# A change to a kernel

A Trainium2 kernel in raw Bass. Each change is traced through the code before it is run; then its result is given, and at the end why.

## The inputs

From the reference program:

~~~python
D_MODEL = 1024
BATCH = 1
SEQ = 1024
DEPTH = 1
PLE_DIM = 256
EPS = 1e-6
RG_WIDTH = 512
RG_BLOCKS = 8
RG_BLOCK_DIM = RG_WIDTH // RG_BLOCKS
RG_CONV = 4
RG_C = 8.0
FOX_HEADS = 8
FOX_HEAD_DIM = 64
FOX_WIDTH = FOX_HEADS * FOX_HEAD_DIM
FOX_QBLOCK = 128
FOX_F_BIAS = 3.0
ML_HEADS = 4
ML_HEAD_DIM = 128
ML_WIDTH = ML_HEADS * ML_HEAD_DIM
ML_CHUNK = 128
ML_F_BIAS = 3.0
MIX_WIDTH = RG_WIDTH + FOX_WIDTH + ML_WIDTH
IN_SIZES = (RG_WIDTH, RG_WIDTH,
            FOX_WIDTH, FOX_WIDTH, FOX_WIDTH, FOX_HEADS, FOX_WIDTH,
            ML_WIDTH, ML_WIDTH, ML_WIDTH, ML_HEADS, ML_HEADS, ML_WIDTH, ML_WIDTH)
IN_WIDTH = sum(IN_SIZES)
kernel_name = "hybrid_rglru_fox_mlstm_parallel_heads"
_drawn_inputs = setup_inputs
def setup_inputs(seed: int = 0) -> dict:
    key = jax.random.key(seed)
    ks = jax.random.split(key, 20)
    def nrm(k, shape, scale):
        return scale * jax.random.normal(k, shape, jnp.float32)
    u = jax.random.uniform(ks[10], (DEPTH, RG_WIDTH), jnp.float32, minval=0.9, maxval=0.999)
    a0 = u ** (1.0 / RG_C)
    rg_lambda = jnp.log(a0) - jnp.log1p(-a0)
    return {
        "x": nrm(ks[0], (BATCH, SEQ, D_MODEL), 1.0),
        "p": nrm(ks[1], (DEPTH, BATCH, SEQ, PLE_DIM), 1.0),
        "norm_g": 1.0 + nrm(ks[2], (DEPTH, D_MODEL), 0.02),
        "w_in": nrm(ks[3], (DEPTH, D_MODEL, IN_WIDTH), D_MODEL ** -0.5),
        "rg_conv_w": nrm(ks[4], (DEPTH, RG_CONV, RG_WIDTH), RG_CONV ** -0.5),
        "rg_conv_b": nrm(ks[5], (DEPTH, RG_WIDTH), 0.01),
        "rg_wa": nrm(ks[6], (DEPTH, RG_BLOCKS, RG_BLOCK_DIM, RG_BLOCK_DIM), RG_BLOCK_DIM ** -0.5),
        "rg_ba": nrm(ks[7], (DEPTH, RG_WIDTH), 0.01),
        "rg_wx": nrm(ks[8], (DEPTH, RG_BLOCKS, RG_BLOCK_DIM, RG_BLOCK_DIM), RG_BLOCK_DIM ** -0.5),
        "rg_bx": nrm(ks[9], (DEPTH, RG_WIDTH), 0.01),
        "rg_lambda": rg_lambda,
        "fox_b_f": FOX_F_BIAS + nrm(ks[11], (DEPTH, FOX_HEADS), 0.5),
        "fox_q_g": 1.0 + nrm(ks[12], (DEPTH, FOX_HEAD_DIM), 0.02),
        "fox_k_g": 1.0 + nrm(ks[13], (DEPTH, FOX_HEAD_DIM), 0.02),
        "ml_b_i": nrm(ks[14], (DEPTH, ML_HEADS), 0.5),
        "ml_b_f": ML_F_BIAS + nrm(ks[15], (DEPTH, ML_HEADS), 0.5),
        "w_out": nrm(ks[16], (DEPTH, MIX_WIDTH, D_MODEL), (MIX_WIDTH ** -0.5) * ((2 * DEPTH) ** -0.5)),
        "ple_norm_g": 1.0 + nrm(ks[17], (DEPTH, D_MODEL), 0.02),
        "w_ple_gate": nrm(ks[18], (DEPTH, D_MODEL, D_MODEL), D_MODEL ** -0.5),
        "w_ple": nrm(ks[19], (DEPTH, PLE_DIM, D_MODEL), 0.5 * PLE_DIM ** -0.5),
    }
def setup_inputs(seed=0):
    import zlib
    import numpy as np
    out = dict(_drawn_inputs(seed))
    spreads = {}
    factors = {'rg_conv_b': 4.632,
     'rg_ba': 64.0,
     'rg_bx': 64.0,
     'fox_b_f': 25.064,
     'fox_q_g': 8.0,
     'fox_k_g': 8.0,
     'ml_b_f': 21.477,
     'ple_norm_g': 64.0}
    for name, (base, spread) in spreads.items():
        noise = np.random.default_rng([zlib.crc32(name.encode()), seed]).standard_normal(out[name].shape)
        drawn = base * np.exp(spread * noise) if base else spread * noise
        out[name] = __import__('jax').numpy.asarray(drawn.astype(out[name].dtype))
    for name, factor in factors.items():
        out[name] = (out[name] * factor).astype(out[name].dtype)
    return out
~~~

## The kernel

This version passes the check below. Parts that the changes do not touch are left out, as marked.

~~~python
from contextlib import ExitStack
import concourse.bass as bass
from concourse import mybir
ALU = mybir.AluOpType
ACT = mybir.ActivationFunctionType
AX_X = mybir.AxisListType.X
F32 = mybir.dt.float32
FR = mybir.dt.float32r
P = 128
S = 1024
D = 1024
KD = D // P
HALF = 512
SB = S // P
PLE = 256
KP = PLE // P
EPS = 1e-6
KB = 1024
RG_W, FOX_W, ML_W = 512, 512, 512
FOX_H, FOX_D = 8, 64
ML_H = 4
CH = 128
# ... lines 23 to 29 left out
UNIT = {
    None: [],
    "F": [(C_FQ, 0), (C_FK, 1), (C_FV, 0), (C_FG, 1)],
    "M": [(C_MQ, 0), (C_MK, 1), (C_MV, 2), (C_MO, 0), (C_MG, 1)],
    "R": [(C_RX, 0), (C_RG, 1)],
}
# ... lines 36 to 43 stand in the diff
FA, FD = 13, 8
MA, MD = 16, 21
RA, RD = 9, 11
def ngroups(t):
    return sum(i % SB // 4 + 1 for i in range(t))
def uses(kind, turn, b):
    slot = UNIT[kind][b][1]
# ... lines 51 to 56 left out
def hybrid(nc, x, p, norm_g, w_in, conv_w, conv_b, wa, ba, wx, bx, lam, fox_b_f, q_g, k_g, ml_b_i, ml_b_f,
           w_out, ple_g, w_gate, w_ple, out):
    ctx = ExitStack()
    with ctx:
# ... lines 61 to 63 left out
        def at(name, shape, dt, off):
            size = 4
            for n in shape[1:]:
                size *= n
            assert BASE + off + size <= top, (name, off, size)
            return nc.alloc_sbuf_tensor_at(name, shape, dt, offset=BASE + off)
        def sem(name):
            return ctx.enter_context(nc.semaphore(name))
        uh = at("uh", [P, KD, S], FR, 0)
        ul = at("ul", [P, KD, S], FR, 32 * KB)
        W0 = 64 * KB
        wraw = [at(f"wraw{i}", [P, KD, P], F32, W0 + 4 * KB * i) for i in range(3)]
        wh = [at(f"wh{i}", [P, KD, P], FR, W0 + 4 * KB * (3 + i)) for i in range(3)]
# ... lines 77 to 83 stand in the diff
        maskf = at("maskf", [P, P], F32, C + 1024)
        maskr = at("maskr", [P, P], FR, C + 1536)
        headmean = at("headmean", [P, P], F32, C + 2048)
        prm = at("prm", [P, 96], F32, C + 2560)
        gcol = at("gcol", [96, 2], F32, C + 2560 + 384)
        cols = at("cols", [P, NC, 4, 4], F32, C + 3072)
        tri = at("tri", [P, P], F32, C + 3584)
# ... lines 91 to 97 stand in the diff
        wgl = at("wgl", [P, KD, 96], FR, S1 + 4 * KB)
        xb = at("xb", [P, S], F32, Y1)
        ex = at("ex", [P, S], F32, Y1 + 4 * KB)
        lf = at("lf", [P, S], F32, Y1 + 8 * KB)
# ... lines 102 to 113 left out
        ot = at("ot", [P, S], F32, Y2 + 12 * KB)
# ... lines 115 to 137 left out
        clo = [at(f"clo{i}", [P, CV], FR, Y0 + 12 * KB + 544 * (3 + i)) for i in range(2)]
        ti2 = [at(f"ti{i}", [P, CV], F32, Y0 + 12 * KB + 544 * (5 + i)) for i in range(2)]
        xc, tr, ti, tt, l1, l2, tg = [at(n, [P, S], F32, S1 + 4 * KB * i) for i, n in
                                      enumerate(("xc", "tr", "ti", "tt", "l1", "l2", "tg"))]
# ... lines 142 to 158 stand in the diff
        p_s = [ps[1], ps[2]]
        p_t, p_o = ps[3][:, 0:HALF], ps[3][:, HALF:]
        g_dram = nc.dram_tensor("g_scratch", [ML_H, S], F32).ap()
# ... lines 162 to 172 left out
        s_z, s_ze = sem("z_half_done"), sem("z_half_saved")
# ... lines 174 to 187 left out
        s_unit = sem("unit_finished")
# ... lines 189 to 195 left out
        s_ra, s_rd, s_rg, s_rw = sem("rg_act"), sem("rg_dve"), sem("rg_gates"), sem("rg_weights_loaded")
        s_rz = sem("rg_weights_cleared")
        s_oh, s_ow = sem("wo_hi"), sem("wo_split")
# ... lines 199 to 206 stand in the diff
        block = ctx.enter_context(nc.Block())
        def blocks(kind, turn):
            n = len(UNIT[kind])
            return [(FIRST[kind] + n * turn + b, slot, c0 + P * turn) for b, (c0, slot) in enumerate(UNIT[kind])]
        @block.sync
        def _(sp):
            for i in range(SB):
                sp.dma_start(xt[:, i, :], x[0, i * P:(i + 1) * P, :]).then_inc(s_x[i // 4], 16)
            def load_blocks(kind, turn):
                for b, (B, slot, col) in enumerate(blocks(kind, turn)):
                    if not (isinstance(B, int) and B < 3):
                        sp.wait_ge(s_ws, B - 2)
                    sp.dma_start(wraw[slot][:, :, :], w_cols[:, :, bass.ds(col, P)]).then_inc(s_wd[slot], 16)
            for kind in "FMR":
# ... lines 221 to 248 stand in the diff
            g.memset(gcol[:, :], 0.0).then_inc(s_gb0, 1)
            g.memset(ident[:, :], 0.0).then_inc(s_id0, 1)
            g.memset(maskf[:, :], 0.0).then_inc(s_id0, 1)
# ... lines 252 to 283 left out
            def split(kind, turn):
                for b, (B, slot, _) in enumerate(blocks(kind, turn)):
                    g.wait_ge(s_wd[slot], 16 * uses(kind, turn, b))
                    if not (isinstance(B, int) and B < 3):
                        g.wait_ge(s_z, 2 * (B - 1))
                    g.tensor_tensor(tick[:, 2:3], tick[:, 0:1], tick[:, 1:2], ALU.add)
                    g.tensor_copy(wh[slot][:, :, :], wraw[slot][:, :, :]).then_inc(s_wh, 1)
                    g.wait_ge(s_wh, B)
                    g.tensor_tensor(wl[slot][:, :, :], wraw[slot][:, :, :], wh[slot][:, :, :],
                                    ALU.subtract).then_inc(s_ws, 1)
            for kind in "FMR":
# ... lines 295 to 314 stand in the diff
            def z_steps(kind, turn):
                for b, (B, slot, _) in enumerate(blocks(kind, turn)):
                    for half in range(2):
                        if half == 0:
                            pe.wait_ge(s_ws, B)
                        pe.wait_ge(s_ze, 2 * B + half - 1)
                        for k in range(KD):
                            cs = slice(half * HALF, (half + 1) * HALF)
# ... lines 323 to 325 left out
                            if k == KD - 1:
                                last.then_inc(s_z, 1)
# ... lines 328 to 346 left out
            for half in range(2):
                cs = slice(half * HALF, (half + 1) * HALF)
# ... lines 349 to 353 left out
            first = z_steps("F", 0)
# ... lines 355 to 363 left out
            def fox(a, kind, turn):
# ... lines 365 to 367 left out
                for n in range(2):
# ... lines 369 to 371 left out
                    for half in range(2):
                        cs = slice(half * HALF, (half + 1) * HALF)
# ... lines 374 to 436 left out
            def mlstm(m, kind, turn):
# ... lines 438 to 458 left out
                for c in range(NC):
                    o = p_s[0][:, c * CH:(c + 1) * CH]
                    cs = slice(c * CH, (c + 1) * CH)
# ... lines 462 to 467 left out
                for c in range(NC):
                    cs = slice(c * CH, (c + 1) * CH)
# ... lines 470 to 504 left out
            def rglru(r, kind, turn):
                steps = z_steps(kind, turn)
                run(steps, 8)
                pe.wait_ge(s_unit, 8 + r + 1)
                pe.wait_ge(s_rw, 64 * (r + 1))
                pe.wait_ge(s_rd, RD * r + 4)
                for gate in range(2):
                    for half in range(2):
                        cs = slice(half * HALF, (half + 1) * HALF)
                        last = mm(p_s[gate][:, cs], wad[:, gate, :], xc[:, cs], start=True, stop=True)
                    last.then_inc(s_rg, 1)
                run(steps, 100)
            with pe.Fori(0, TURNS - 1) as a:
                fox(a, "F", a + 1)
            fox(TURNS - 1, "M", 0)
            with pe.Fori(0, TURNS - 1) as a:
                mlstm(a, "M", a + 1)
            mlstm(TURNS - 1, "R", 0)
# ... lines 523 to 566 stand in the diff
                        pe.wait_ge(free, i)
# ... lines 568 to 578 stand in the diff
            with nc.allow_non_contiguous_dma(reason="small parameter columns"):
                def col(c, n, src):
                    act.dma_start(prm[:, c:c + n], src.rearrange("l (k p) -> (l p) k", p=P)).then_inc(s_par, 16)
# ... lines 582 to 589 left out
                for h in range(2):
                    act.dma_start(prm[64 * h:64 * h + 64, 48:49], q_g.rearrange("l d -> d l")).then_inc(s_par, 16)
                    act.dma_start(prm[64 * h:64 * h + 64, 49:50], k_g.rearrange("l d -> d l")).then_inc(s_par, 16)
# ... lines 593 to 626 left out
            for half in range(2):
                cs = slice(half * HALF, (half + 1) * HALF)
# ... lines 629 to 672 left out
            def fox(a, kind, turn):
# ... lines 674 to 696 left out
                for half in range(2):
                    act.wait_ge(s_vt, 2 * a + half + 1)
                    src = (p_t, p_o)[half].rearrange("p (i h d) -> p i h d", i=4, h=2)
# ... lines 700 to 706 left out
                def probs(t):
# ... lines 708 to 712 left out
                    af(pr[t % 2][:, 0:n], p_s[t % 2][:, 0:n], ACT.Exp, bias=sm[:, t % 2:t % 2 + 1],
                       accum_out=sm[:, 2 + t % 2:3 + t % 2]).then_inc(s_ex, 1)
                probs(0)
                for t in range(16):
# ... lines 717 to 730 left out
                    hi, lo = (slice(0, 64), slice(64, 128)) if h == 0 else (slice(64, 128), slice(0, 64))
                    af(oc[hi, :], p_o[lo, 0:2 * P], ACT.Copy).then_inc(s_oc, 1)
                    save(kind, turn, done + upto[t], state, frees)
            def mlstm(m, kind, turn):
# ... lines 735 to 741 left out
                act.wait_ge(s_unit, 4 + m + 1)
                act.dma_start(eg[:, :, :].rearrange("p c t -> p (c t)"),
                              g_dram[bass.ds(m, 1), :].broadcast_to([P, S])).then_inc(s_mg, 16)
                act.dma_start(dec[:, :], wl_dram[bass.ds(m, 1), :].broadcast_to([P, NC])).then_inc(s_mg, 16)
                act.wait_ge(s_ze, 2 * B0 + 2)
                af(qth[:, :], zst[0][:, :], ACT.Copy).then_inc(s_ma, 1)
                act.wait_ge(s_md, MD * m + 1)
                af(kth[:, :], zst[1][:, :], ACT.Copy).then_inc(s_ma, 1)
                for half in range(2):
                    act.wait_ge(s_mvt, 2 * m + half + 1)
                    af(vh2[:, 4 * half:4 * half + 4, 0:P], (p_t, p_o)[half].rearrange("p (c e) -> p c e", e=P),
                       ACT.Copy).then_inc(s_ma, 1)
                act.wait_ge(s_mg, 32 * (m + 1))
                act.wait_ge(s_md, MD * m + 2)
                for c in range(NC):
                    af(eg[:, c, :], eg[:, c, :], ACT.Exp, bias=ucol[:, c, 0:1], scale=-1.0).then_inc(s_ma, 1)
                act.wait_ge(s_md, MD * m + 10)
                af(kwh[:, :, :].rearrange("p c d -> p (c d)"), zst[1][:, :], ACT.Copy).then_inc(s_ma, 1)
                act.wait_ge(s_md, MD * m + 14)
# ... lines 761 to 767 stand in the diff
                    if c < NC - 1:
                        act.wait_ge(s_mc, (NC - 1) * m + c + 1)
                        if c > 0:
                            act.wait_ge(s_mi, NC * m + c)
                        af(chi[(c + 1) % 2][:, :], cf[:, :], ACT.Copy).then_inc(s_mch, 1)
                    act.wait_ge(s_mi, NC * m + c + 1)
                    if c > 1:
                        act.wait_ge(s_mh, NC * m + c - 1)
                    af(ti2[c % 2][:, :], (p_t, p_o)[c % 2][:, 0:CV], ACT.Identity, scale=ucol[:, c, 2:3])\
# ... lines 777 to 782 stand in the diff
                B0 = FIRST["R"] + 2 * r
                frees = [(s_rd, RD * r + 4), (s_rd, RD * r + 11)]
                act.wait_ge(s_unit, 8 + r + 1)
                act.wait_ge(s_rz, 1)
                for gate, w in enumerate((wa, wx)):
                    for b in range(2):
                        act.dma_start(wad[64 * b:64 * b + 64, gate, 64 * b:64 * b + 64],
                                      w[0, bass.ds(2 * r + b, 1), :, :].rearrange("o c d -> (o c) d")).then_inc(s_rw, 16)
                act.wait_ge(s_ze, 2 * B0 + 4)
# ... lines 792 to 802 stand in the diff
                af(tr[:, :], tr[:, :], ACT.Exp, scale=-1.0).then_inc(s_ra, 1)
# ... lines 804 to 809 stand in the diff
            with act.Fori(0, TURNS - 1) as a:
                fox(a, "F", a + 1)
            fox(TURNS - 1, "M", 0)
            with act.Fori(0, TURNS - 1) as a:
                mlstm(a, "M", a + 1)
            mlstm(TURNS - 1, "R", 0)
# ... lines 816 to 855 stand in the diff
            v.memset(headmean[:, :], 0.0).then_inc(s_hm, 1)
            dve.wait_ge(s_hm, 1)
            v.memset(headmean[0:64, 0:64], 1.0 / FOX_D).then_inc(s_hm, 1)
            v.memset(headmean[64:128, 64:128], 1.0 / FOX_D).then_inc(s_hm, 1)
            for half in range(2):
                dve.wait_ge(s_rstd, half + 1)
                for i in range(4 * half, 4 * half + 4):
                    v.tensor_scalar(xt[:, i, :], xt[:, i, :], prm[:, 80 + i:81 + i], None, ALU.mult).then_inc(s_xn, 1)
            dve.wait_ge(s_par, PARAMS * 16)
            v.tensor_scalar(prm[:, 54:55], prm[:, 48:49], FOX_D ** -0.5, None, ALU.mult).then_inc(s_pc, 1)
            for n in range(16):
                half, k = n // KD, n % KD
                cs = slice(half * HALF, (half + 1) * HALF)
# ... lines 869 to 925 left out
            def fox(a):
# ... lines 927 to 944 left out
                for half in range(2):
                    dve.wait_ge(s_vh, 2 * a + half + 1)
                    src = (p_t, p_o)[half].rearrange("p (i h d) -> p i h d", i=4, h=2)
                    dst = vhl[:, 4 * half:4 * half + 4, :, :]
# ... lines 949 to 960 left out
                def scale(t):
# ... lines 962 to 969 left out
                for t in range(16):
# ... lines 971 to 973 left out
                    for g in range(i // 4 + 1):
# ... lines 975 to 977 left out
                        v.tensor_tensor(pt[:, j0:j1, P:], p_t[:, 0:(j1 - j0) * P].rearrange("p (j q) -> p j q", q=P),
                                        pt[:, j0:j1, 0:P], ALU.subtract).then_inc(s_pl, 1)
                    if t < 15:
                        scale(t + 1)
                    hi = slice(0, 64) if h == 0 else slice(64, 128)
                    dve.wait_ge(s_oc, 16 * a + t + 1)
                    v.tensor_tensor(oc[hi, :], p_o[hi, 0:2 * P], oc[hi, :], ALU.add).then_inc(s_oa, 1)
                    dve.wait_ge(s_oa, 16 * a + t + 1)
# ... lines 986 to 996 stand in the diff
                v.tensor_scalar(zst[1][:, :], zst[1][:, :], CH ** -0.5, None, ALU.mult).then_inc(s_md, 1)
                v.tensor_copy(ucol[:, :, :], cols[:, :, :, bass.ds(m, 1)].rearrange("p c q o -> p c (q o)"))\
                    .then_inc(s_md, 1)
# ... lines 1000 to 1003 left out
                v.tensor_tensor(qtl[:, :], zst[0][:, :], qth[:, :], ALU.subtract).then_inc(s_md, 1)
                dve.wait_ge(s_ma, MA * m + 2)
                v.tensor_tensor(ktl[:, :], zst[1][:, :], kth[:, :], ALU.subtract).then_inc(s_md, 1)
                for half in range(2):
                    dve.wait_ge(s_ma, MA * m + 3 + half)
                    v.tensor_tensor(vl2[:, 4 * half:4 * half + 4, 0:P], (p_t, p_o)[half].rearrange(
                        "p (c e) -> p c e", e=P), vh2[:, 4 * half:4 * half + 4, 0:P], ALU.subtract).then_inc(s_md, 1)
                dve.wait_ge(s_mkt, m + 1)
                dve.wait_ge(s_md, MD * m + 7)
                v.tensor_tensor(zst[1][:, :].rearrange("p (c d) -> p c d", d=P), p_s[1][:, :].rearrange(
                    "p (c d) -> p c d", d=P), bc(ucol[:, :, 3], P), ALU.mult).then_inc(s_md, 1)
                dve.wait_ge(s_ma, MA * m + 13)
                v.tensor_tensor(kwl[:, :, :].rearrange("p c d -> p (c d)"), zst[1][:, :],
                                kwh[:, :, :].rearrange("p c d -> p (c d)"), ALU.subtract).then_inc(s_md, 1)
# ... lines 1018 to 1020 left out
                for half in range(2):
                    cs = slice(half * HALF, (half + 1) * HALF)
# ... lines 1023 to 1030 left out
                for c in range(NC):
                    if c < NC - 1:
# ... lines 1033 to 1035 left out
                        v.scalar_tensor_tensor(cf[:, :], cf[:, :], dec[:, c:c + 1], p_s[1][:, (c % 2) * HALF:][:, 0:CV],
                                               ALU.mult, ALU.add).then_inc(s_mc, 1)
# ... lines 1038 to 1048 left out
                v.tensor_tensor(den[:, :], den[:, :], ucol[:, :, 1], ALU.max).then_inc(s_md, 1)
                dve.wait_ge(s_md, MD * m + 19)
                v.reciprocal(den[:, :], den[:, :]).then_inc(s_md, 1)
                dve.wait_ge(s_md, MD * m + 20)
# ... lines 1053 to 1059 stand in the diff
                              .rearrange("p q o -> p (q o)")).then_inc(s_rd, 1)
                dve.wait_ge(s_ra, RA * r + 1)
                for j in range(1, 4):
                    if j > 1:
# ... lines 1064 to 1076 stand in the diff
                dve.wait_ge(s_rd, RD * r + 9)
# ... lines 1078 to 1084 stand in the diff
            fox(TURNS - 1)
            dve.wait_ge(s_unit, 5)
            v.memset(vh2[:, :, P:P + 1].bitcast(F32), 1.0).then_inc(s_mone, 1)
            v.memset(vh2[:, :, P + 1:CV].bitcast(F32), 0.0).then_inc(s_mone, 1)
            v.memset(vl2[:, :, P:CV].bitcast(F32), 0.0).then_inc(s_mone, 1)
            with dve.Fori(0, TURNS - 1) as a:
                mlstm(a)
            mlstm(TURNS - 1)
            dve.wait_ge(s_unit, 9)
# ... lines 1094 to 1139 stand in the diff
        "fox_b_f", "fox_q_g", "fox_k_g", "ml_b_i", "ml_b_f", "w_out", "ple_norm_g", "w_ple_gate", "w_ple"]
def kernel(**inputs):
    import numpy as _np
# ... lines 1143 to 1154 left out
~~~

## The check

Each version is built for the chip and then run in the instruction-level simulator with its race detector on. The run must end, and the outputs must be finite and agree with the reference within bounds. A version can fail by a data race, a semaphore race, a deadlock, NaN or inf, wrong values, a read of memory that it has not written, or a refusal by the build. The simulator fills memory that was never written with NaN and refuses most reads of bytes that still belong to an earlier tile.

## Change 1, to the kernel above

~~~diff
--- before.py
+++ after.py
@@ -36,8 +36,7 @@
 TURNS = 4
 FIRST = {None: 0, "F": 1, "M": 1 + 4 * 4, "R": 1 + 4 * 4 + 4 * 5}
 BEFORE = {"F": 0, "M": 4, "R": 8}
-YROW = {"R": 0, "F": 4, "M": 8}
-EORD = [4, 5, 6, 7, 8, 9, 10, 11, 0, 1, 2, 3]
+FOX_ROW = RG_W // P
 def spread(total, slots):
     return [total * (n + 1) // slots for n in range(slots)]
 PARAMS = 14
@@ -77,7 +76,7 @@
         wl = [at(f"wl{i}", [P, KD, P], FR, W0 + 4 * KB * (6 + i)) for i in range(3)]
         Y = 100 * KB
         yt = at("yt", [P, 12, S], F32, Y)
-        Y0, Y1, Y2 = Y, Y + 16 * KB, Y + 32 * KB
+        Y1, Y2, Y0 = Y, Y + 16 * KB, Y + 32 * KB
         C = Y + 48 * KB
         ident = at("ident", [P, P], F32, C)
         identr = at("identr", [P, P], FR, C + 512)
@@ -91,7 +90,7 @@
         SC = C + 4096
         zst = [at(f"zst{i}", [P, S], F32, SC + 4 * KB * i) for i in range(5)]
         S1 = SC + 20 * KB
-        xt = at("xt", [P, SB, D], F32, Y0)
+        xt = at("xt", [P, SB, D], F32, Y)
         junk = at("junk", [P, SB, D], F32, 0)
         wgraw = at("wgraw", [P, KD, 16], F32, S1)
         wgh = at("wgh", [P, KD, 96], FR, S1 + 1 * KB)
@@ -142,17 +141,19 @@
         wad = at("wad", [P, 2, P], F32, S1 + 28 * KB)
         rcol = at("rcol", [P, 8], F32, S1 + 35 * KB + 256)
         wo = at("wo", [P, 12, 2, D], FR, 0)
-        raw = zst[2:5]
-        ysh = [at("ysh0", [P, HALF], FR, 96 * KB), at("ysh1", [P, HALF], FR, S1 + 29 * KB)]
-        ysl = [at("ysl0", [P, HALF], FR, 98 * KB), at("ysl1", [P, HALF], FR, S1 + 31 * KB)]
-        ht = [at(f"h{i}", [P, D], F32, S1 + 4 * KB * i) for i in range(7)] + [at("h7", [P, D], F32, SC)]
-        hq = [at(f"hq{i}", [P, D], F32, Y + 4 * KB * i) for i in range(2)]
+        raw = zst[2:4]
+        ysh = [at("ysh0", [P, HALF], FR, 96 * KB), at("ysh1", [P, HALF], FR, SC)]
+        ysl = [at("ysl0", [P, HALF], FR, 98 * KB), at("ysl1", [P, HALF], FR, SC + 2 * KB)]
+        ht = at("ht", [P, SB, D], F32, S1)
+        junk2 = at("junk2", [P, D], F32, Y)
         hth = [at(f"hth{i}", [P, KD, P], FR, Y + (8 + 4 * i) * KB) for i in range(2)]
         htl = [at(f"htl{i}", [P, KD, P], FR, Y + (16 + 4 * i) * KB) for i in range(2)]
         th = [at(f"th{i}", [P, D], F32, Y + (24 + 4 * i) * KB) for i in range(2)]
         praw = at("praw", [P, SB, PLE], F32, Y + 32 * KB)
         pth = [at(f"pth{i}", [P, KP, P], FR, Y + (40 + i) * KB) for i in range(2)]
         ptl = [at(f"ptl{i}", [P, KP, P], FR, Y + (42 + i) * KB) for i in range(2)]
+        pcol = at("pcol", [P, 2], F32, C + 2560 + 448)
+        hr = at("hr", [P, 4], F32, C + 2560 + 480)
         tick = at("tick", [P, 4], F32, C + 2560 + 416)
         ps = [ctx.enter_context(nc.psum_tensor(f"ps{i}", [P, 2 * HALF], F32)) for i in range(4)]
         pz = [ps[0][:, 0:HALF], ps[0][:, HALF:]]
@@ -199,8 +200,8 @@
         s_od = [sem(f"wo_loaded{i}") for i in range(3)]
         s_yh, s_yl, s_om = sem("y_hi"), sem("y_lo"), sem("out_row_block_multiplied")
         s_hx, s_h, s_pp = sem("h_x_loaded"), sem("h_ready"), sem("p_loaded")
-        s_psc = sem("w_gate_scaled")
-        s_q1, s_q2, s_q3, s_q4 = sem("h_sumsq"), sem("h_ln"), sem("h_rstd"), sem("h_scaled")
+        s_pg, s_ob, s_hr = sem("ple_norm_column"), sem("out_block_done"), sem("h_eps_ready")
+        s_q1, s_q2, s_q3 = sem("h_sumsq"), sem("h_ln"), sem("h_rstd")
         s_qt, s_qh, s_ql = sem("hT_ready"), sem("hT_hi"), sem("hT_lo")
         s_gt2, s_th, s_t1, s_fin = sem("gate_ready"), sem("tanh_ready"), sem("gated"), sem("final_ready")
         s_out = sem("out_saved")
@@ -221,28 +222,30 @@
                 load_blocks(kind, 0)
                 with sp.Fori(1, TURNS) as turn:
                     load_blocks(kind, turn)
-            for n in range(22):
-                if n == 0:
-                    sp.wait_ge(s_unit, 9)
-                if n >= 3:
-                    sp.wait_ge(s_ow, n - 2)
-                if n < 12:
-                    src = w_out[0, EORD[n] * P:(EORD[n] + 1) * P, :]
-                elif n < 20:
-                    src = w_gate[0, (n - 12) * P:(n - 11) * P, :]
-                else:
-                    src = w_ple[0, (n - 20) * P:(n - 19) * P, :]
-                sp.dma_start(raw[n % 3][:, :], src).then_inc(s_od[n % 3], 16)
-                if n == 9:
-                    sp.wait_ge(s_unit, 13)
-                    for i in range(SB):
-                        sp.dma_start(ht[i][:, :], x[0, i * P:(i + 1) * P, :]).then_inc(s_hx, 16)
+            def load_rows(src, n):
+                for b in range(2):
+                    if not isinstance(n, int) or n:
+                        sp.wait_ge(s_ow, 2 * n + b - 1)
+                    sp.dma_start(raw[b][:, :], src(b)).then_inc(s_od[b], 16)
+            sp.wait_ge(s_unit, 9)
+            load_rows(lambda b: w_out[0, (FOX_ROW + b) * P:(FOX_ROW + b + 1) * P, :], 0)
+            with sp.Fori(1, 4) as n:
+                load_rows(lambda b: w_out[0, bass.ds((2 * n + (FOX_ROW + b)) * P, P), :], n)
+            with sp.Fori(4, 6) as n:
+                load_rows(lambda b: w_out[0, bass.ds((2 * n - (8 - b)) * P, P), :], n)
+            sp.wait_ge(s_unit, 13)
+            for i in range(SB):
+                sp.dma_start(ht[:, i, :], x[0, i * P:(i + 1) * P, :]).then_inc(s_hx, 16)
+            with sp.Fori(6, 10) as n:
+                load_rows(lambda b: w_gate[0, bass.ds((2 * n - (12 - b)) * P, P), :], n)
+            load_rows(lambda b: w_ple[0, b * P:(b + 1) * P, :], 10)
             sp.wait_ge(s_yl, 24)
             sp.wait_ge(s_yh, 24)
             sp.dma_start(praw[:, :, :], p[0, 0].rearrange("(i q) c -> q i c", q=P)).then_inc(s_pp, 16)
-            for i in range(SB):
+            with sp.Fori(0, SB) as i:
                 sp.wait_ge(s_fin, i + 1)
-                sp.dma_start(out[0, i * P:(i + 1) * P, :], ht[i][:, :]).then_inc(s_out, 16)
+                sp.dma_start(out[0, bass.ds(i * P, P), :], ht[:, bass.ds(i, 1), :].rearrange("p o d -> p (o d)"))\
+                    .then_inc(s_out, 16)
             sp.wait_ge(s_out, 16 * SB)
         @block.gpsimd
         def _(g):
@@ -295,20 +298,6 @@
                 split(kind, 0)
                 with g.Fori(1, TURNS) as turn:
                     split(kind, turn)
-            for n in range(22):
-                slot = n if n < 12 else n - 12
-                g.wait_ge(s_od[n % 3], 16 * (n // 3 + 1))
-                if n == 0:
-                    g.wait_ge(s_z, 90)
-                if n >= 12:
-                    g.wait_ge(s_om, 12 + slot + 1)
-                src = raw[n % 3]
-                if 12 <= n < 20:
-                    g.tensor_scalar(src[:, :], src[:, :], prm[:, 8 + slot:9 + slot], None, ALU.mult).then_inc(s_psc, 1)
-                    g.wait_ge(s_psc, slot + 1)
-                g.tensor_copy(wo[:, slot, 0, :], src[:, :]).then_inc(s_oh, 1)
-                g.wait_ge(s_oh, n + 1)
-                g.tensor_tensor(wo[:, slot, 1, :], src[:, :], wo[:, slot, 0, :], ALU.subtract).then_inc(s_ow, 1)
         @block.tensor
         def _(pe):
             mm = nc.tensor.matmul
@@ -523,44 +512,53 @@
             with pe.Fori(0, TURNS - 1) as a:
                 rglru(a, "R", a + 1)
             rglru(TURNS - 1, None, 0)
+            def row_block(grp, n, b):
+                first, final = isinstance(n, int) and n == 0, isinstance(n, int) and n == 11
+                if grp == 0:
+                    pe.wait_ge(s_ow, n + 1)
+                pe.wait_ge(s_yl, n + (12 * grp + 1))
+                for i in range(4):
+                    if first and grp == 0:
+                        if i == 0:
+                            pe.wait_ge(s_ze, 90)
+                        if i == 1:
+                            pe.wait_ge(s_ra, RA * (TURNS - 1) + 4)
+                    if first and grp == 1:
+                        pe.wait_ge(s_h, i + 1)
+                    sl = slice(i * P, (i + 1) * P)
+                    for dh in range(2):
+                        cs = slice(dh * HALF, (dh + 1) * HALF)
+                        o = ps[i][:, cs]
+                        w_hi, w_lo = [wo[:, bass.ds(n, 1), j, cs].rearrange("p o d -> p (o d)") for j in range(2)]
+                        mm(o, ysh[b][:, sl], w_hi, start=first, stop=False)
+                        mm(o, ysh[b][:, sl], w_lo, start=False, stop=False)
+                        last = mm(o, ysl[b][:, sl], w_hi, start=False, stop=final)
+                    if final and i < 3:
+                        last.then_inc(s_ob, 1)
+                last.then_inc(s_om, 1)
             for grp in range(2):
-                for n in range(12):
-                    u = 12 * grp + n
-                    if grp == 0:
-                        pe.wait_ge(s_ow, n + 1)
-                        if n == 0:
-                            pe.wait_ge(s_unit, 13)
-                    pe.wait_ge(s_yh, u + 1)
-                    pe.wait_ge(s_yl, u + 1)
-                    for i in range(4):
-                        if grp and n == 0:
-                            pe.wait_ge(s_h, i + 1)
-                        sl = slice(i * P, (i + 1) * P)
-                        for dh in range(2):
-                            cs = slice(dh * HALF, (dh + 1) * HALF)
-                            o = ps[i][:, cs]
-                            mm(o, ysh[n % 2][:, sl], wo[:, n, 0, cs], start=(n == 0), stop=False)
-                            mm(o, ysh[n % 2][:, sl], wo[:, n, 1, cs], start=False, stop=False)
-                            last = mm(o, ysl[n % 2][:, sl], wo[:, n, 0, cs], start=False, stop=(n == 11))
-                    last.then_inc(s_om, 1)
+                row_block(grp, 0, 0)
+                row_block(grp, 1, 1)
+                with pe.Fori(1, 5) as n:
+                    row_block(grp, 2 * n, 0)
+                    row_block(grp, 2 * n + 1, 1)
+                row_block(grp, 10, 0)
+                row_block(grp, 11, 1)
             def h_transposes(i):
-                pe.wait_ge(s_q4, i + 1)
                 if i == 0:
-                    pe.wait_ge(s_h, 8)
+                    pe.wait_ge(s_h, 6)
                     pe.wait_ge(s_pp, 16)
                 else:
                     pe.wait_ge(s_ql, i)
                 for k in range(KD):
-                    nc.tensor.transpose(ps[1][:, k * P:(k + 1) * P], hq[i % 2][:, k * P:(k + 1) * P], ident[:, :])
+                    nc.tensor.transpose(ps[1][:, k * P:(k + 1) * P], ht[:, i, k * P:(k + 1) * P], ident[:, :])
                 for k in range(KP):
                     last = nc.tensor.transpose(ps[0][:, k * P:(k + 1) * P], praw[:, i, k * P:(k + 1) * P], ident[:, :])
                 last.then_inc(s_qt, 1)
-            h_transposes(0)
-            for i in range(SB):
-                if i < SB - 1:
-                    h_transposes(i + 1)
+            def gated(i, b):
                 if i == 0:
                     pe.wait_ge(s_ow, 22)
+                    pe.wait_ge(s_h, 8)
                 pe.wait_ge(s_ql, i + 1)
                 for dst, hi, lo, k0, nk, free in ((ps[2], hth, htl, 0, KD, s_th), (ps[3], pth, ptl, KD, KP, s_t1)):
                     if i:
@@ -568,11 +566,16 @@
                     for half in range(2):
                         cs = slice(half * HALF, (half + 1) * HALF)
                         for k in range(nk):
-                            mm(dst[:, cs], hi[i % 2][:, k, :], wo[:, k0 + k, 0, cs], start=(k == 0), stop=False)
-                            mm(dst[:, cs], hi[i % 2][:, k, :], wo[:, k0 + k, 1, cs], start=False, stop=False)
-                            last = mm(dst[:, cs], lo[i % 2][:, k, :], wo[:, k0 + k, 0, cs], start=False,
+                            mm(dst[:, cs], hi[b][:, k, :], wo[:, k0 + k, 0, cs], start=(k == 0), stop=False)
+                            mm(dst[:, cs], hi[b][:, k, :], wo[:, k0 + k, 1, cs], start=False, stop=False)
+                            last = mm(dst[:, cs], lo[b][:, k, :], wo[:, k0 + k, 0, cs], start=False,
                                       stop=(k == nk - 1))
                     last.then_inc(s_gt2, 1)
+            h_transposes(0)
+            for i in range(SB):
+                if i < SB - 1:
+                    h_transposes(i + 1)
+                gated(i, i % 2)
         @block.scalar
         def _(act):
             af = nc.scalar.activation
@@ -761,7 +764,7 @@
                 af(sch[:, :], eg[:, :, :].rearrange("p c t -> p (c t)"), ACT.Copy).then_inc(s_ma, 1)
                 act.wait_ge(s_ze, 2 * (B0 + 4) + 2)
                 af(zst[3][:, :], zst[3][:, :], ACT.Tanh, scale=0.5).then_inc(s_ma, 1)
-                af(yt[:, bass.ds(8 + m, 1), :].rearrange("p o s -> p (o s)"), zst[4][:, :], ACT.Tanh, scale=0.5)\
+                af(yt[:, bass.ds(4 + m, 1), :].rearrange("p o s -> p (o s)"), zst[4][:, :], ACT.Tanh, scale=0.5)\
                     .then_inc(s_ma, 1)
                 save(kind, turn, done, state, frees)
                 for c in range(NC):
@@ -777,6 +780,31 @@
                         .then_inc(s_mt, 1)
                     save(kind, turn, done + upto[c], state, frees)
                 save(kind, turn, total, state, frees)
+            def loads(n, b):
+                return 8 * (n - b) + 16
+            def rows(grp, n, b, weights=None):
+                first = isinstance(n, int) and n == 0
+                if grp == 0:
+                    if first:
+                        act.wait_ge(s_z, 90)
+                        act.wait_ge(s_rd, RD * (TURNS - 1) + 4)
+                    act.wait_ge(s_od[b], loads(n, b))
+                    af(wo[:, bass.ds(n, 1), 0, :].rearrange("p o d -> p (o d)"), raw[b][:, :], ACT.Copy)\
+                        .then_inc(s_oh, 1)
+                if isinstance(n, int) and n == 11:
+                    act.wait_ge(s_unit, 13)
+                if not (isinstance(n, int) and n < 2) or grp:
+                    act.wait_ge(s_om, n + (12 * grp - 1))
+                af(ysh[b][:, :], yt[:, bass.ds(n, 1), grp * HALF:(grp + 1) * HALF].rearrange("p o s -> p (o s)"),
+                   ACT.Copy).then_inc(s_yh, 1)
+                if weights:
+                    act.wait_ge(s_od[b], loads(n + 10, b))
+                    to = wo[:, bass.ds(n - 2, 1), 0, :].rearrange("p o d -> p (o d)")
+                    if weights == "gate":
+                        act.wait_ge(s_pg, n - 1)
+                        af(to, raw[b][:, :], ACT.Identity, scale=pcol[:, b:b + 1]).then_inc(s_oh, 1)
+                    else:
+                        af(to, raw[b][:, :], ACT.Copy).then_inc(s_oh, 1)
             def rglru(r, kind, turn):
                 state = [0]
                 total = 16 * len(UNIT[kind])
@@ -792,11 +820,15 @@
                 act.wait_ge(s_rd, RD * r + 1)
                 af(xc[:, :], zst[0][:, :], ACT.Identity, bias=rcol[:, 4:5], scale=rcol[:, 3:4]).then_inc(s_ra, 1)
                 af(tg[:, :], zst[1][:, :], ACT.Tanh, scale=0.5).then_inc(s_ra, 1)
+                if kind is None:
+                    rows(0, 0, 0)
                 save(kind, turn, min(8, total), state, frees)
                 for gate, o in enumerate((tr, ti)):
                     act.wait_ge(s_rg, 2 * r + gate + 1)
                     af(o[:, :], p_s[gate][:, :], ACT.Tanh, bias=rcol[:, 5 + gate:6 + gate], scale=0.5)\
                         .then_inc(s_ra, 1)
+                if kind is None:
+                    rows(0, 1, 1)
                 act.wait_ge(s_rd, RD * r + 5)
                 af(tt[:, :], tr[:, :], ACT.Tanh).then_inc(s_ra, 1)
                 act.wait_ge(s_ra, RA * r + 5)
@@ -804,6 +836,8 @@
                 act.wait_ge(s_rd, RD * r + 6)
                 af(l1[:, :], tt[:, :], ACT.Ln, scale=2.0).then_inc(s_ra, 1)
                 af(l2[:, :], tt[:, :], ACT.Ln, bias=prm[:, 53:54]).then_inc(s_ra, 1)
+                if kind is None:
+                    rows(0, 2, 0)
                 act.wait_ge(s_rd, RD * r + 7)
                 af(l1[:, :], l1[:, :], ACT.Exp, scale=0.5).then_inc(s_ra, 1)
                 save(kind, turn, total, state, frees)
@@ -816,40 +850,58 @@
             with act.Fori(0, TURNS - 1) as a:
                 rglru(a, "R", a + 1)
             rglru(TURNS - 1, None, 0)
-            for u in range(24):
-                n, grp = u % 12, u // 12
-                act.wait_ge(s_unit, 13)
-                if u >= 2:
-                    act.wait_ge(s_om, u - 1)
-                if u == 0:
-                    act.wait_ge(s_z, 90)
-                af(ysh[n % 2][:, :], yt[:, EORD[n], grp * HALF:(grp + 1) * HALF], ACT.Copy).then_inc(s_yh, 1)
-            def h_stats(i):
-                act.wait_ge(s_h, i + 1)
-                if i == 0:
+            rows(0, 3, 1)
+            with act.Fori(2, 5) as n:
+                rows(0, 2 * n, 0)
+                rows(0, 2 * n + 1, 1)
+            rows(0, 10, 0)
+            rows(0, 11, 1)
+            rows(1, 0, 0)
+            rows(1, 1, 1)
+            with act.Fori(1, 5) as n:
+                rows(1, 2 * n, 0, "gate")
+                rows(1, 2 * n + 1, 1, "gate")
+            rows(1, 10, 0, "ple")
+            rows(1, 11, 1, "ple")
+            def halves(i, b):
+                act.wait_ge(s_qt, i + 1)
+                if isinstance(i, int) and i == 0:
                     act.wait_ge(s_yl, 24)
-                if i >= 2:
+                    act.wait_ge(s_yh, 24)
+                if not (isinstance(i, int) and i < 2):
+                    act.wait_ge(s_gt2, 2 * (i - 1))
+                af(hth[b][:, :, :].rearrange("p k s -> p (k s)"), ps[1][:, :], ACT.Copy)
+                af(pth[b][:, :, :].rearrange("p k s -> p (k s)"), ps[0][:, 0:KP * P], ACT.Copy).then_inc(s_qh, 1)
+            def stats(i, b):
+                c = hr[:, b:b + 1]
+                if not (isinstance(i, int) and i < 2):
+                    act.wait_ge(s_th, i - 1)
+                if not (isinstance(i, int) and i == 0):
+                    act.wait_ge(s_q1, i)
+                af(junk2[:, :], ht[:, bass.ds(i, 1), :].rearrange("p o d -> p (o d)"), ACT.Square, accum_out=c)\
+                    .then_inc(s_q1, 1)
+                act.wait_ge(s_q1, i + 1)
+                af(c, c, ACT.Ln, bias=hr[:, 2:3], scale=4.0 / D).then_inc(s_q2, 1)
+                act.wait_ge(s_q2, i + 1)
+                af(c, c, ACT.Exp, scale=-0.5).then_inc(s_q3, 1)
+            def gate(i, b):
+                act.wait_ge(s_gt2, 2 * i + 1)
+                act.wait_ge(s_q3, i + 1)
+                if not (isinstance(i, int) and i < 2):
                     act.wait_ge(s_fin, i - 1)
-                af(th[i % 2][:, :], ht[i][:, :], ACT.Square, accum_out=prm[:, 80 + i:81 + i]).then_inc(s_q1, 1)
-                act.wait_ge(s_q1, i + 1)
-                af(prm[:, 80 + i:81 + i], prm[:, 80 + i:81 + i], ACT.Ln, bias=prm[:, 52:53], scale=1.0 / D)\
-                    .then_inc(s_q2, 1)
-                act.wait_ge(s_q2, i + 1)
-                af(prm[:, 80 + i:81 + i], prm[:, 80 + i:81 + i], ACT.Exp, scale=-0.5).then_inc(s_q3, 1)
-            act.wait_ge(s_yh, 24)
-            h_stats(0)
-            h_stats(1)
-            for i in range(SB):
-                act.wait_ge(s_qt, i + 1)
-                if i >= 2:
-                    act.wait_ge(s_gt2, 2 * (i - 1))
-                af(hth[i % 2][:, :, :].rearrange("p k s -> p (k s)"), ps[1][:, :], ACT.Copy)
-                af(pth[i % 2][:, :, :].rearrange("p k s -> p (k s)"), ps[0][:, 0:KP * P], ACT.Copy).then_inc(s_qh, 1)
-                act.wait_ge(s_gt2, 2 * i + 1)
-                act.wait_ge(s_q4, min(i + 2, SB))
-                af(th[i % 2][:, :], ps[2][:, :], ACT.Tanh, scale=0.5).then_inc(s_th, 1)
-                if i + 2 < SB:
-                    h_stats(i + 2)
+                af(th[b][:, :], ps[2][:, :], ACT.Tanh, scale=hr[:, b:b + 1]).then_inc(s_th, 1)
+            halves(0, 0)
+            act.wait_ge(s_hr, 1)
+            stats(0, 0)
+            halves(1, 1)
+            stats(1, 1)
+            gate(0, 0)
+            with act.Fori(1, 4) as n:
+                for b in range(2):
+                    halves(2 * n + b, b)
+                    stats(2 * n + b, b)
+                    gate(2 * n + (b - 1), 1 - b)
+            gate(7, 1)
         @block.vector
         def _(dve):
             v = nc.vector
@@ -986,11 +1038,11 @@
                     v.tensor_tensor(ot[hi, i * P:(i + 1) * P], oc[hi, 0:P], oc[hi, P:], ALU.add).then_inc(s_ot, 1)
                 dve.wait_ge(s_ot, 16 * a + 16)
                 dve.wait_ge(s_og, a + 1)
-                v.scalar_tensor_tensor(yt[:, bass.ds(4 + a, 1), :].rearrange("p o s -> p (o s)"), ot[:, :], 0.5,
+                v.scalar_tensor_tensor(yt[:, bass.ds(a, 1), :].rearrange("p o s -> p (o s)"), ot[:, :], 0.5,
                                        og[:, :], ALU.mult, ALU.mult).then_inc(s_unit, 1)
             def mlstm(m):
                 B0 = FIRST["M"] + 5 * m
-                yrow = yt[:, bass.ds(8 + m, 1), :].rearrange("p o s -> p (o s)")
+                yrow = yt[:, bass.ds(4 + m, 1), :].rearrange("p o s -> p (o s)")
                 e2 = eg[:, :, :].rearrange("p c t -> p (c t)")
                 dve.wait_ge(s_unit, 4 + m + 1)
                 dve.wait_ge(s_ze, 2 * (B0 + 1) + 2)
@@ -1053,7 +1105,28 @@
                 v.tensor_tensor(hn[:, :, 0:P], hn[:, :, 0:P], bc(den[:, :], P), ALU.mult).then_inc(s_md, 1)
                 dve.wait_ge(s_mht, m + 1)
                 v.scalar_tensor_tensor(yrow, p_s[0][:, :], 0.25, yrow, ALU.mult, ALU.mult).then_inc(s_unit, 1)
-            def rglru(r):
+            def rows(grp, n, b, weights=None):
+                if grp == 0:
+                    dve.wait_ge(s_oh, n + 1)
+                    w = wo[:, bass.ds(n, 1), :, :].rearrange("p o j d -> p (o j) d")
+                    v.tensor_tensor(w[:, 1, :], raw[b][:, :], w[:, 0, :], ALU.subtract).then_inc(s_ow, 1)
+                dve.wait_ge(s_yh, n + (12 * grp + 1))
+                v.tensor_tensor(ysl[b][:, :], yt[:, bass.ds(n, 1), grp * HALF:(grp + 1) * HALF]
+                                .rearrange("p o s -> p (o s)"), ysh[b][:, :], ALU.subtract).then_inc(s_yl, 1)
+                if weights:
+                    dve.wait_ge(s_oh, n + 11)
+                    w = wo[:, bass.ds(n - 2, 1), :, :].rearrange("p o j d -> p (o j) d")
+                    if weights == "gate":
+                        dve.wait_ge(s_pg, n - 1)
+                        v.scalar_tensor_tensor(w[:, 1, :], raw[b][:, :], pcol[:, b:b + 1], w[:, 0, :], ALU.mult,
+                                               ALU.subtract).then_inc(s_ow, 1)
+                    else:
+                        v.tensor_tensor(w[:, 1, :], raw[b][:, :], w[:, 0, :], ALU.subtract).then_inc(s_ow, 1)
+            def ple_column(n, b):
+                if not (isinstance(n, int) and n < 4):
+                    dve.wait_ge(s_ow, n + 9)
+                v.tensor_copy(pcol[:, b:b + 1], prm[:, 8:16][:, bass.ds(n - 2, 1)]).then_inc(s_pg, 1)
+            def rglru(r, last=False):
                 stt = v.scalar_tensor_tensor
                 dve.wait_ge(s_unit, 8 + r + 1)
                 v.tensor_copy(rcol[:, :], prm[:, 16:48].rearrange("p (q k) -> p q k", k=4)[:, :, bass.ds(r, 1)]
@@ -1064,13 +1137,19 @@
                         dve.wait_ge(s_rd, RD * r + j)
                     stt(xc[:, j:], zst[0][:, 0:S - j], rcol[:, 3 - j:4 - j], xc[:, j:], ALU.mult, ALU.add)\
                         .then_inc(s_rd, 1)
+                if last:
+                    rows(0, 0, 0)
                 dve.wait_ge(s_ra, RA * r + 3)
                 v.tensor_scalar(tr[:, :], tr[:, :], 1.0, rcol[:, 7:8], ALU.add, ALU.mult).then_inc(s_rd, 1)
+                if last:
+                    rows(0, 1, 1)
                 dve.wait_ge(s_ra, RA * r + 6)
                 v.tensor_scalar(tt[:, :], tt[:, :], 1e-18, None, ALU.max).then_inc(s_rd, 1)
                 dve.wait_ge(s_ra, RA * r + 8)
                 v.tensor_tensor(l1[:, :], l1[:, :], l2[:, :], ALU.subtract).then_inc(s_rd, 1)
                 stt(xc[:, :], ti[:, :], 1.0, xc[:, :], ALU.add, ALU.mult).then_inc(s_rd, 1)
+                if last:
+                    rows(0, 2, 0)
                 dve.wait_ge(s_rd, RD * r + 8)
                 dve.wait_ge(s_ra, RA * r + 9)
                 stt(xc[:, :], xc[:, :], 0.5, l1[:, :], ALU.mult, ALU.mult).then_inc(s_rd, 1)
@@ -1078,7 +1157,7 @@
                 v.tensor_tensor_scan(ti[:, :], tr[:, :], xc[:, :], 0.0, ALU.mult, ALU.add).then_inc(s_rd, 1)
                 stt(tg[:, :], tg[:, :], 1.0, zst[1][:, :], ALU.add, ALU.mult).then_inc(s_rd, 1)
                 dve.wait_ge(s_rd, RD * r + 11)
-                stt(yt[:, bass.ds(r, 1), :].rearrange("p o s -> p (o s)"), ti[:, :], 0.5, tg[:, :], ALU.mult,
+                stt(yt[:, bass.ds(8 + r, 1), :].rearrange("p o s -> p (o s)"), ti[:, :], 0.5, tg[:, :], ALU.mult,
                     ALU.mult).then_inc(s_unit, 1)
             with dve.Fori(0, TURNS - 1) as a:
                 fox(a)
@@ -1094,46 +1173,60 @@
             v.memset(wad[:, :, :], 0.0).then_inc(s_rz, 1)
             with dve.Fori(0, TURNS - 1) as a:
                 rglru(a)
-            rglru(TURNS - 1)
+            rglru(TURNS - 1, last=True)
             def save_h(i):
                 dve.wait_ge(s_hx, 16 * SB)
-                dve.wait_ge(s_om, 12 * (i // 4 + 1))
-                v.tensor_tensor(ht[i][:, :], ht[i][:, :], ps[i % 4][:, :], ALU.add).then_inc(s_h, 1)
-            for u in range(24):
-                n, grp = u % 12, u // 12
-                if u == 12:
-                    for i in range(4):
-                        save_h(i)
-                dve.wait_ge(s_yh, u + 1)
-                v.tensor_tensor(ysl[n % 2][:, :], yt[:, EORD[n], grp * HALF:(grp + 1) * HALF], ysh[n % 2][:, :],
-                                ALU.subtract).then_inc(s_yl, 1)
+                if i % 4 < 3:
+                    dve.wait_ge(s_ob, 3 * (i // 4) + i % 4 + 1)
+                else:
+                    dve.wait_ge(s_om, 12 * (i // 4 + 1))
+                v.tensor_tensor(ht[:, i, :], ht[:, i, :], ps[i % 4][:, :], ALU.add).then_inc(s_h, 1)
+            rows(0, 3, 1)
+            with dve.Fori(2, 5) as n:
+                rows(0, 2 * n, 0)
+                rows(0, 2 * n + 1, 1)
+            rows(0, 10, 0)
+            rows(0, 11, 1)
+            rows(1, 0, 0)
+            for i in range(4):
+                save_h(i)
+            rows(1, 1, 1)
+            ple_column(2, 0)
+            ple_column(3, 1)
+            with dve.Fori(1, 4) as n:
+                for b in range(2):
+                    rows(1, 2 * n + b, b, "gate")
+                    ple_column(2 * n + (b + 2), b)
+            rows(1, 8, 0, "gate")
+            rows(1, 9, 1, "gate")
+            rows(1, 10, 0, "ple")
+            rows(1, 11, 1, "ple")
+            v.memset(hr[:, 2:3], 4.0 * EPS).then_inc(s_hr, 1)
             for i in range(4, 8):
                 save_h(i)
-            def h_scale(i):
-                dve.wait_ge(s_q3, i + 1)
-                if i >= 2:
-                    dve.wait_ge(s_qt, i - 1)
-                v.tensor_scalar(hq[i % 2][:, :], ht[i][:, :], prm[:, 80 + i:81 + i], None, ALU.mult).then_inc(s_q4, 1)
-            dve.wait_ge(s_yl, 24)
-            h_scale(0)
-            h_scale(1)
-            for i in range(SB):
+            def lows(i, b):
                 dve.wait_ge(s_qh, i + 1)
-                if i >= 2:
+                if not (isinstance(i, int) and i < 2):
                     dve.wait_ge(s_gt2, 2 * (i - 1))
-                v.tensor_tensor(htl[i % 2][:, :, :].rearrange("p k s -> p (k s)"), ps[1][:, :],
-                                hth[i % 2][:, :, :].rearrange("p k s -> p (k s)"), ALU.subtract)
-                v.tensor_tensor(ptl[i % 2][:, :, :].rearrange("p k s -> p (k s)"), ps[0][:, 0:KP * P],
-                                pth[i % 2][:, :, :].rearrange("p k s -> p (k s)"), ALU.subtract).then_inc(s_ql, 1)
+                v.tensor_tensor(htl[b][:, :, :].rearrange("p k s -> p (k s)"), ps[1][:, :],
+                                hth[b][:, :, :].rearrange("p k s -> p (k s)"), ALU.subtract)
+                v.tensor_tensor(ptl[b][:, :, :].rearrange("p k s -> p (k s)"), ps[0][:, 0:KP * P],
+                                pth[b][:, :, :].rearrange("p k s -> p (k s)"), ALU.subtract).then_inc(s_ql, 1)
+            def final(i, b):
+                h = ht[:, bass.ds(i, 1), :].rearrange("p o d -> p (o d)")
                 dve.wait_ge(s_th, i + 1)
                 dve.wait_ge(s_gt2, 2 * i + 2)
-                v.scalar_tensor_tensor(th[i % 2][:, :], th[i % 2][:, :], 1.0, ps[3][:, :], ALU.add, ALU.mult)\
-                    .then_inc(s_t1, 1)
+                v.scalar_tensor_tensor(th[b][:, :], th[b][:, :], 1.0, ps[3][:, :], ALU.add, ALU.mult).then_inc(s_t1, 1)
                 dve.wait_ge(s_t1, i + 1)
-                v.scalar_tensor_tensor(ht[i][:, :], th[i % 2][:, :], 0.5, ht[i][:, :], ALU.mult, ALU.add)\
-                    .then_inc(s_fin, 1)
-                if i + 2 < SB:
-                    h_scale(i + 2)
+                v.scalar_tensor_tensor(h, th[b][:, :], 0.5, h, ALU.mult, ALU.add).then_inc(s_fin, 1)
+            lows(0, 0)
+            lows(1, 1)
+            final(0, 0)
+            with dve.Fori(1, 4) as n:
+                for b in range(2):
+                    lows(2 * n + b, b)
+                    final(2 * n + (b - 1), 1 - b)
+            final(7, 1)
 def bc(ap, n):
     return ap.unsqueeze(2).broadcast_to([ap.shape[0], ap.shape[1], n])
 _INS = ["x", "p", "norm_g", "w_in", "rg_conv_w", "rg_conv_b", "rg_wa", "rg_ba", "rg_wx", "rg_bx", "rg_lambda",
~~~

### Trace

1. Inventory in diff order.
- Constants: `YROW`/`EORD` go and `FOX_ROW = 4` comes.
- Layout: `Y1, Y2, Y0 = Y, Y+16K, Y+32K`, `xt` at Y.
- Tail buffers: `raw` is zst[2:4]; `ysh1`/`ysl1` sit at SC; `ht` is one 32 KB tile at S1; `junk2`, `pcol`, `hr` are new.
- Semaphores: `s_pg`, `s_ob`, `s_hr` added; `s_psc`, `s_q4` dropped.
- SP: loads and stores in loops. GpSimd: weight split removed.
- PE: `row_block`, `h_transposes`, `gated`.
- ACT: `rows`, `halves`, `stats`, `gate`; yt row 4+m.
- DVE: `rows`, `ple_column`, `save_h`, `lows`, `final`; yt rows a, 4+m, 8+r.

2. Does the row renaming keep places and weights together? F rows 4..7 lay in Y1, M rows 8..11 in Y2, R rows 0..3 in Y0. Now F rows 0..3 lie at Y = Y1, M rows 4..7 at Y2, R rows 8..11 at Y0, so each family keeps its region. Loads: n=0 gives w_out rows 4,5; n=1..3 `2n+4+b` gives 6..11; n=4,5 `2n-(8-b)` gives 0..3. That matches F, M, R.

3. `xt` now covers Y1 and Y2 instead of Y0 and Y1. Is something in Y2 written before xt is consumed? The printed `ot` there is written in `fox`, after DVE's prelude. The other Y2 tenants are in left-out lines, so that part stays undecided. `xb` at Y1 already shared bytes with xt.

4. Space. `ht` ends at S1+32K, `rcol` starts at S1+35K+256, and the old `ysl1` ended at S1+33K. In the parameter area, gcol is 384..392, tick 416..432, pcol 448..456, hr 480..496, and cols starts at 512. Nothing overlaps.

5. raw loads: load k=2n+b waits `s_ow` >= k-1, meaning split k-2 is done. For k=2 that is 1, for k=12 it is 11, for k=21 it is 20. ACT waits `loads(n,b)=8(n-b)+16`: n=0 gives 16, n=2 gives 32, n=11 gives 96; load 12 gives 112, the seventh on slot 0. One DMA per semaphore is in flight, as the Trainium skill asks for DMA completion counts.

6. May ACT write wo[0] over `uh` inside the last rglru? `act.wait_ge(s_z, 90)` covers 45 blocks times two, and that frees uh, ul, wh, wl. ysh1 over zst[0]: the same row waits `s_rd` RD*3+4, the third convolution tap, so zst[0] has been read; ACT's own read precedes that tap through `s_ra`. ysl1 follows `s_yh`. zst[1] is needed later and untouched.

7. Deadlock in the interleaving. ACT row 0 needs s_rd+4, which DVE gives before its row 0; DVE then needs s_oh 1 and s_yh 1. ACT's tanh needs `s_rg`, and PE needs s_rd+4, besides `s_unit` and `s_rw`, which do not depend on the new rows. DVE's row 1 needs s_oh 2 after both tanhs. ACT's next wait, s_rd+5, is raised before DVE's row 1. ACT row 2 needs `s_om` 1: PE row 0 needs s_ow 1, s_yl 1, s_ze 90, s_ra+4, all already due. DVE's row 2 stands before its s_ra+9 wait, and ACT raises s_oh 3 first. No cycle.

8. PSUM at row 0: ps[0] waits `s_ze` 90; ps[1], ps[2] wait `s_ra` +4 (xc, tg, two tanhs). ps[3] was last read in mlstm, before s_unit 9. Each bank gets `start=first` only at the literal n=0, and stop only at the literal 11.

9. ysh reuse: ACT waits `s_om` >= u-1 for u=n+12*grp, row u-2. u=2 gives 1, u=12 gives 11, u=23 gives 22. yt row 11 waits s_unit 13; rows 8..10 follow ACT's rglru wait of s_unit 12.

10. Gate weights into wo[n-2] during group 1: s_om >= n+11 means row n-2 of group 1 is done. DVE's half follows s_oh n+11 (n=2: 13). pcol: column n replaces n-2 after s_ow n+9, the count of split n+8, whose hi part ACT has already made. n=4 gives 13, n=9 gives 18. s_pg reaches 8, and ACT at n=9 waits 8. Gate indices n-2 run 0..7; ple goes to wo[8], wo[9], which `gated` reads as k0=KD.

11. save_h: i=0..2 wait s_ob 1..3, i=3 waits s_om 12; i=4..6 wait s_ob 4..6, i=7 waits s_om 24. Group 1 waits s_h i+1 per pair of banks, and DVE saves before rows(1,1). x is loaded after s_unit 13, when the rglru buffers are dead.

12. First transposes use ps[0] and ps[1]: s_h 6 means saves 4 and 5. `gated(0)` takes ps[2], ps[3] after s_h 8. ht[6], ht[7] are transposed after that. praw waits both 24 counts, and `halves(0)` does too, so junk2, hth and th land on spent yt rows.

13. Tail loop: PE runs T0, T1, G0, T2, G1. ACT halves(2) needs s_qt 3 and s_gt2 2; T2 needs only s_ql 2, and DVE's lows(1) precedes final(0). G1 needs s_th 1 and s_t1 1, both before that point. Middle: gate(3) uses slot 1, waits s_fin 2, and final(1) is earlier. Last: n=3, b=1 does halves(7), gate(6); then gate(7,1). DVE mirrors it. Slots agree with `2n+(b-1), 1-b`. Final overwrites ht[i] after s_th i+1, which follows both stats(i) and the transposes.

14. Numbers: hr = exp(-0.5 ln(4*sumsq/D + 4eps)) is rstd/2, used as the tanh scale, equal to the old 0.5 after scaling h; ple_g stays in the weights. hr[:,2] is written by DVE and guarded by s_hr. hr[b] is rewritten after s_th i-1. junk2 rewrites wait s_q1. ACT and DVE operands are SBUF or a single PSUM input, and the scales are [P,1], as the Trainium skill allows.

15. Forecast: every printed new access meets a wait. The riskiest new access is ysh1 over zst[0] during the last rglru, closed by `act.wait_ge(s_rd, RD * (TURNS - 1) + 4)`. What remains is the unseen Y2 tenants against xt. A pass is expected; should it fail, a race there would be likeliest.

Verdict before the run: it passes the check (chance of passing: 82 in 100).

### Result

The version passed the check.

## Why change 1 passed

A near version was refused by the build:

~~~text
AssertionError: SBUF tensor hr_159 offset=171088 not aligned to 32
  line 1251, in kernel: hybrid(nc, *args)
  line 156, in hybrid: hr = at("hr", [P, 4], F32, C + 2560 + 464)
  line 68, in at: return nc.alloc_sbuf_tensor_at(name, shape, dt, offset=BASE + off)
~~~

From that version to this one:

~~~diff
--- before.py
+++ after.py
@@ -154,5 +154,5 @@
         ptl = [at(f"ptl{i}", [P, KP, P], FR, Y + (42 + i) * KB) for i in range(2)]
         pcol = at("pcol", [P, 2], F32, C + 2560 + 448)
-        hr = at("hr", [P, 4], F32, C + 2560 + 464)
+        hr = at("hr", [P, 4], F32, C + 2560 + 480)
         tick = at("tick", [P, 4], F32, C + 2560 + 416)
         ps = [ctx.enter_context(nc.psum_tensor(f"ps{i}", [P, 2 * HALF], F32)) for i in range(4)]
@@ -546,24 +546,21 @@
                 row_block(grp, 11, 1)
             def h_transposes(i):
-                if isinstance(i, int) and i == 0:
+                if i == 0:
                     pe.wait_ge(s_h, 6)
                     pe.wait_ge(s_pp, 16)
                 else:
                     pe.wait_ge(s_ql, i)
-                hi = ht[:, bass.ds(i, 1), :].rearrange("p o d -> p (o d)")
-                pi = praw[:, bass.ds(i, 1), :].rearrange("p o d -> p (o d)")
                 for k in range(KD):
-                    nc.tensor.transpose(ps[1][:, k * P:(k + 1) * P], hi[:, k * P:(k + 1) * P], ident[:, :])
+                    nc.tensor.transpose(ps[1][:, k * P:(k + 1) * P], ht[:, i, k * P:(k + 1) * P], ident[:, :])
                 for k in range(KP):
-                    last = nc.tensor.transpose(ps[0][:, k * P:(k + 1) * P], pi[:, k * P:(k + 1) * P], ident[:, :])
+                    last = nc.tensor.transpose(ps[0][:, k * P:(k + 1) * P], praw[:, i, k * P:(k + 1) * P], ident[:, :])
                 last.then_inc(s_qt, 1)
             def gated(i, b):
-                first = isinstance(i, int) and i == 0
-                if first:
+                if i == 0:
                     pe.wait_ge(s_ow, 22)
                     pe.wait_ge(s_h, 8)
                 pe.wait_ge(s_ql, i + 1)
                 for dst, hi, lo, k0, nk, free in ((ps[2], hth, htl, 0, KD, s_th), (ps[3], pth, ptl, KD, KP, s_t1)):
-                    if not first:
+                    if i:
                         pe.wait_ge(free, i)
                     for half in range(2):
@@ -576,11 +573,8 @@
                     last.then_inc(s_gt2, 1)
             h_transposes(0)
-            h_transposes(1)
-            gated(0, 0)
-            with pe.Fori(1, 4) as n:
-                for b in range(2):
-                    h_transposes(2 * n + b)
-                    gated(2 * n + (b - 1), 1 - b)
-            gated(7, 1)
+            for i in range(SB):
+                if i < SB - 1:
+                    h_transposes(i + 1)
+                gated(i, i % 2)
         @block.scalar
         def _(act):
~~~

The build rule comes from the near version's message, not from a skill page: `alloc_sbuf_tensor_at` refuses an SBUF tensor whose offset is not a multiple of 32. The Trainium skill asks only that an operand start at a multiple of its element size, 4 bytes for fp32. The allocator's demand is the stricter of the two.

The new `hr` was the place to break. At `C + 2560 + 464` it landed at 171088 = 5346 × 32 + 16, which is a multiple of 4 but not of 32. At `C + 2560 + 480` it lands at 171104 = 5347 × 32. `pcol` at `+ 448` is 171072 = 5346 × 32. `hr` ends at `+ 496`, below `cols` at `+ 512`, so the move costs no overlap. The near version's refusal names `hr` alone; its tail loops on the PE were not run.

At run time the closest reuse is `ysh[1]` and `ysl[1]` over `zst[0]` while the last `rglru` still runs. `act.wait_ge(s_rd, RD * (TURNS - 1) + 4)` holds ACT until the third tap has read `zst[0]`, and `act.wait_ge(s_z, 90)` frees the bytes of `wo`. The banks are kept by `s_ze` 90, `s_ra` + 4 and `s_h`. The simulator run found no race in any of these.

On a chip. No chip run of this version is shown, and a pass in the simulator leaves that open.

The trace in hindsight. The forecast was right. Steps 5 to 13 decided it, by pairing each reuse with its wait. 

Step 4 added the parameter area up correctly (`pcol` 448..456, `hr` 480..496, `cols` at 512), but tested only overlap. The 32-byte alignment that refused the near version was never checked, so that risk was left open.

Step 3 rested on left-out Y2 tenants, and the pass settles that doubt for the simulator. Step 6's 45 blocks also lean on left-out lines, since the three families give 44 and the first `z` block is not printed.

To carry over. When a change places a new small tensor at a hand-written SBUF offset, check the absolute offset against the allocator's 32-byte rule as well as against its neighbours' bytes. Element alignment alone did not satisfy this builder.
